# A change to a kernel

A Trainium2 kernel in raw Bass. Each change is traced through the code before it is run; then its result is given, and at the end why.

## The inputs

From the reference program:

~~~python
D_MODEL = 1024
BATCH = 1
SEQ = 256
DEPTH = 1
D_MIX = D_MODEL
D_ATTN = D_MIX // 2
HEAD_DIM_ATTN = 64
N_HEADS_ATTN = D_ATTN // HEAD_DIM_ATTN
D_MLSTM = D_MIX - D_ATTN
HEAD_DIM_MLSTM = 128
N_HEADS_MLSTM = D_MLSTM // HEAD_DIM_MLSTM
IN_SPLITS = (D_ATTN, 2 * D_ATTN, 3 * D_ATTN, 3 * D_ATTN + D_MLSTM, 3 * D_ATTN + 2 * D_MLSTM,
             3 * D_ATTN + 3 * D_MLSTM, 3 * D_ATTN + 3 * D_MLSTM + N_HEADS_MLSTM)
D_IN = 3 * D_ATTN + 3 * D_MLSTM + 2 * N_HEADS_MLSTM
DILATED_BRANCHES = ((128, 1), (512, 4), (2048, 16))
MAX_WINDOW = 2048
Q_BLOCK = 128
CONV_K = 4
MLSTM_CHUNK = 64
N_EXPERTS = 32
TOP_K = 4
D_FF = D_MODEL
SWIGLU_LIMIT = 7.0
SWIGLU_ALPHA = 1.702
EXPERT_BLOCK = 128
EPS = 1e-6
kernel_name = 'hybrid_dilated_attn_mlstm_moe'
_drawn_inputs = setup_inputs
def setup_inputs(seed: int = 0) -> dict:
    key = jax.random.key(seed)
    ks = jax.random.split(key, 20)
    def nrm(k, shape, scale):
        return scale * jax.random.normal(k, shape, jnp.float32)
    L = DEPTH
    return {
        'x': nrm(ks[0], (BATCH, SEQ, D_MODEL), 1.0),
        'norm1_g': 1.0 + nrm(ks[1], (L, D_MODEL), 0.1),
        'w_in': nrm(ks[2], (L, D_MODEL, D_IN), D_MODEL ** -0.5),
        'q_norm_g': 1.0 + nrm(ks[3], (L, HEAD_DIM_ATTN), 0.1),
        'k_norm_g': 1.0 + nrm(ks[4], (L, HEAD_DIM_ATTN), 0.1),
        'conv_w': nrm(ks[5], (L, CONV_K, D_MLSTM), CONV_K ** -0.5),
        'conv_b': nrm(ks[6], (L, D_MLSTM), 0.02),
        'w_mq': nrm(ks[7], (L, N_HEADS_MLSTM, HEAD_DIM_MLSTM, HEAD_DIM_MLSTM), HEAD_DIM_MLSTM ** -0.5),
        'w_mk': nrm(ks[8], (L, N_HEADS_MLSTM, HEAD_DIM_MLSTM, HEAD_DIM_MLSTM), HEAD_DIM_MLSTM ** -0.5),
        'b_igate': nrm(ks[9], (L, N_HEADS_MLSTM), 0.1),
        'b_fgate': jnp.linspace(3.0, 6.0, N_HEADS_MLSTM)[None, :] + nrm(ks[10], (L, N_HEADS_MLSTM), 0.1),
        'mh_norm_g': 1.0 + nrm(ks[11], (L, N_HEADS_MLSTM, HEAD_DIM_MLSTM), 0.1),
        'w_out': nrm(ks[12], (L, D_MIX, D_MODEL), D_MIX ** -0.5),
        'norm2_g': 1.0 + nrm(ks[13], (L, D_MODEL), 0.1),
        'w_router': nrm(ks[14], (L, D_MODEL, N_EXPERTS), D_MODEL ** -0.5),
        'b_router': nrm(ks[15], (L, N_EXPERTS), 0.01),
        'w_gate_up': nrm(ks[16], (L, N_EXPERTS, D_MODEL, 2 * D_FF), D_MODEL ** -0.5),
        'b_gate_up': nrm(ks[17], (L, N_EXPERTS, 2 * D_FF), 0.02),
        'w_down': nrm(ks[18], (L, N_EXPERTS, D_FF, D_MODEL), D_FF ** -0.5),
        'b_down': nrm(ks[19], (L, N_EXPERTS, D_MODEL), 0.02),
    }
def setup_inputs(seed=0):
    import zlib
    import numpy as np
    out = dict(_drawn_inputs(seed))
    spreads = {}
    factors = {'b_igate': 64.0, 'b_gate_up': 5.54, 'b_down': 6.461}
    for name, (base, spread) in spreads.items():
        noise = np.random.default_rng([zlib.crc32(name.encode()), seed]).standard_normal(out[name].shape)
        drawn = base * np.exp(spread * noise) if base else spread * noise
        out[name] = __import__('jax').numpy.asarray(drawn.astype(out[name].dtype))
    for name, factor in factors.items():
        out[name] = (out[name] * factor).astype(out[name].dtype)
    return out
~~~

## The kernel

This version passes the check below. Parts that the changes do not touch are left out, as marked.

~~~python
from contextlib import ExitStack
import numpy as np
import concourse.bass as bass
from concourse import mybir
F32 = mybir.dt.float32
BF16 = mybir.dt.bfloat16
I32 = mybir.dt.int32
U32 = mybir.dt.uint32
ALU = mybir.AluOpType
ACT = mybir.ActivationFunctionType
AX = mybir.AxisListType
P = 128
SEQ = 256
D = 1024
T = SEQ // P
KD = D // P
HALF = D // 2
BANK = 512
HA, DA = 8, 64
HM, DM = 4, 128
TAPS = 4
NE, TOPK = 32, 4
FF = D
CAP = 64
ACC = (2, 3, 4, 5)
TURN = (0, 1, 6, 7)
RUN = 2
DRUN = 4
GUN = KD // RUN
DN = KD // DRUN
KINDS = GUN + DN
PIECES = 12
PIECE = RUN * 2 * FF
LAP = 2
LAPS = 14
LAST = NE - 1 - LAP * LAPS
LOADS_A_LAP = KINDS * LAP // PIECES
TINT = (1, 0)
PAIRS = HA // 2
ROUNDS = SEQ // CAP
LIMIT, ALPHA = 7.0, 1.702
EPS = 1e-6
MASKED = -1e30
TAKEN = 1000.0
SW = P + SEQ
WINS = 4
WARM = (5, 4)
RANK = (ACC[2], 6)
ROWS_AT = (7, ACC[3])
# ... lines 50 to 59 left out
def tint(n):
    return TINT[(n - 1) % LAP]
LOAD_ORDER = [(n, k) for n in range(NE - 2) for k in range(KINDS)] + [(n, k) for n in (NE - 2, NE - 1) for k in range(GUN)] \
    + [(n, GUN + c) for n in (NE - 2, NE - 1) for c in range(DN)]
TURN_OF = {nk: i for i, nk in enumerate(LOAD_ORDER)}
def piece_of(n, k):
    return TURN_OF[n, k] % PIECES
def loads_before(n, k):
    return TURN_OF[n, k] // PIECES
IN_HALVES = (piece_of(2, 0), piece_of(2, 1), piece_of(2, GUN))
PIECE_LOADS = [len(range(s, KINDS * NE, PIECES)) + (s in IN_HALVES) for s in range(PIECES)]
def layer_kernel(nc, x, norm1_g, w_in, q_norm_g, k_norm_g, conv_w, conv_b, w_mq, w_mk, b_igate, b_fgate,
                 mh_norm_g, w_out, norm2_g, w_router, b_router, w_gate_up, b_gate_up, w_down, b_down,
                 attn_bias, out):
    with ExitStack() as ctx:
        def sb(name, shape, dt=F32):
            return ctx.enter_context(nc.sbuf_tensor(name, shape, dt))
        def sem(name):
            return ctx.enter_context(nc.semaphore(name))
        ring = sb("ring", [P, PIECES * PIECE])
        def gu_half(s):
            return ring[:, s * PIECE:(s + 1) * PIECE].rearrange("p (j n) -> p j n", j=RUN)
        def down_piece(s):
            return ring[:, s * PIECE:(s + 1) * PIECE].rearrange("p (k n) -> p k n", k=DRUN)
        win = ring[:, 0:4 * PIECE].rearrange("p (b k n) -> p b k n", b=WINS, k=KD)
        wout = [ring[:, s * PIECE:(s + 1) * PIECE].rearrange("p (k n) -> p k n", k=4) for s in (8, 10)]
# ... lines 86 to 92 left out
        PADW = SEQ + TAPS - 1
# ... lines 94 to 119 left out
        mix_flat = ring[:, 11 * PIECE + KD * SEQ:12 * PIECE]
        mix_t = mix_flat.rearrange("p (k n) -> p k n", k=KD)
        rows_i, rows_f, rows_l, rows_b, ones_r = (mix_flat[0:HM, i * SEQ:(i + 1) * SEQ] for i in range(5))
        late = sb("late", [P, 2 * BANK])
        om = late[:, :].rearrange("p (t n) -> p t n", t=T)
        bdn = late[:, 0:BANK]
        act_t = late[:, 0:BANK]
        y_sb = late[:, BANK:2 * BANK]
        xe_flat = sb("xe_t", [P, BANK])
        xe_t = xe_flat[:, :].rearrange("p (k n) -> p k n", k=KD)
        last_t = xe_flat[:, :]
        slot_i = xe_flat[:, 0:2 * CAP].bitcast(I32)
        expert_i = xe_flat[:, 2 * CAP:2 * CAP + NE].bitcast(I32)
        s_sb = sb("s_sb", [P, len(TINT), SEQ])
        gate_t = s_sb[:, 1, 0:P]
        bgu = sb("bgu", [P, BANK])
        row_of = sb("row_of", [P, CAP])
        pickg = sb("pickg", [P, T, 2 * CAP])
# ... lines 138 to 144 left out
        part_t = gate_buf[:, T * TOPK * NE:T * TOPK * NE + T * P].rearrange("p (t n) -> p t n", t=T)
        sig_buf = sb("sig_g", [P, BANK])
        sig_g = sig_buf[:, :]
        rows_a = sig_buf[0:HM, 0:SEQ]
        squares = sig_buf[:, :]
        if_parts = sig_buf[:, SEQ:2 * SEQ]
        up_buf = sb("up_c", [P, BANK])
# ... lines 152 to 155 left out
        qkg = sb("qkg", [P, 2])
        ident = sb("ident", [P, P])
        ones = sb("ones", [P, P])
        before = s_sb[:, 0, 0:P]
        slot = sb("slot", [P, 2 * CAP])
        expert_no = sb("expert_no", [P, NE])
        vec = sb("vec", [P, ROWS])
# ... lines 163 to 181 left out
        gate = sb("gate", [P, T, NE])
        pos = sb("pos", [P, T, NE])
# ... lines 184 to 186 left out
        bank = [ctx.enter_context(nc.psum_tensor(f"bank{i}", [P, BANK], F32)) for i in range(8)]
# ... lines 188 to 197 left out
        ld_bdn = sem("ld_bdn")
        ld_piece = [sem(f"ld_piece{s}") for s in range(PIECES)]
        ld_last = sem("ld_last")
        ld_bgu = sem("ld_bgu")
        pool_step = sem("pool_step")
        consts = sem("consts")
        dve_step = sem("dve_step")
# ... lines 205 to 217 left out
        z_xm = sem("z_xm")
        z_if = sem("z_if")
        z_v = sem("z_v")
        z_fill = sem("z_fill")
# ... lines 222 to 283 left out
        gates_ready = sem("gates_ready")
        ranks = sem("ranks")
        gate_turned = sem("gate_turned")
        bank6_read = sem("bank6_read")
        pmax_ready = sem("pmax_ready")
        pmax_turned = sem("pmax_turned")
        flag_ready = sem("flag_ready")
        pos_ready = sem("pos_ready")
        picked = sem("picked")
        picked_t0 = sem("picked_t0")
        gathered_q0 = sem("gathered_q0")
        xr_other = sem("xr_other")
        xe_early = sem("xe_early")
# ... lines 297 to 301 left out
        gu_used = sem("gu_used")
        gu_row_used = sem("gu_row_used")
        d_rows_used = sem("d_rows_used")
# ... lines 305 to 311 left out
        slots_turned = sem("slots_turned")
# ... lines 313 to 315 left out
        d_used = sem("d_used")
        y_spread = sem("y_spread")
# ... lines 318 to 321 left out
        BLOCKS = [0, HALF, 3 * HALF, 2 * HALF, 4 * HALF, 5 * HALF]
        def overflow(eng):
            eng.wait_ge(flag_ready, 1)
            return eng.value_load(flag[0:1, 0:1], min_val=0, max_val=1)
        block = ctx.enter_context(nc.Block())
        @block.sync
        def _(sp):
            def load_gu(e, h, s):
                sp.dma_start(gu_half(s), w_gate_up[0, e, h * RUN * P:(h + 1) * RUN * P, :].rearrange("(p j) n -> p j n", j=RUN))\
                    .then_inc(ld_piece[s], 16)
            def load_d(e, c, s, halves=False):
                rows = w_down[0, e, c * DRUN * P:(c + 1) * DRUN * P, :].rearrange("(p j) n -> p j n", j=DRUN)
                if halves:
                    sp.dma_start(down_piece(s)[:, 0:DRUN // 2, :], rows[:, 0:DRUN // 2, :]).then_inc(ld_piece[s], 16)
                    sp.dma_start(down_piece(s)[:, DRUN // 2:DRUN, :], rows[:, DRUN // 2:DRUN, :]).then_inc(ld_last, 16)
                else:
                    sp.dma_start(down_piece(s), rows).then_inc(ld_piece[s], 16)
            def load_win(b):
                sp.dma_start(win[:, b % WINS, :, :], w_in0[:, :, BLOCKS[b]:BLOCKS[b] + HALF]).then_inc(ld_win[b], 16)
# ... lines 341 to 370 left out
            for b in (4, 5):
                sp.wait_ge(z_q, 2 * (b - WINS) + 2)
                load_win(b)
            for b, used, n in ((2, z_xm, 2), (3, z_v, 2), (0, z_fill, 2)):
                sp.wait_ge(used, n)
                load_gu(0, b, b)
                if b == 2:
                    for i in range(4):
                        sp.dma_start(bgu[i * NE:(i + 1) * NE, :], b_gate_up[0, :, i * BANK:(i + 1) * BANK]).then_inc(ld_bgu, 16)
            sp.wait_ge(qkm, 4)
            load_d(0, 0, 4)
            sp.wait_ge(z_fill, 4)
            load_gu(0, 1, 1)
            sp.wait_ge(mix_a, 4)
# ... lines 385 to 392 left out
            sp.wait_ge(mix_m, HM)
            for g in range(2 * T):
                sp.dma_start(bdn[g * NE:(g + 1) * NE, :], b_down[0, :, (g % 2) * BANK:(g % 2 + 1) * BANK]).then_inc(ld_bdn, 16)
            sp.wait_ge(mixed, 4)
            load_d(1, 0, 10)
            sp.wait_ge(logit_parts, T)
            load_d(1, 1, 11)
            def free_of(base, n, k):
                at = TURN_OF[n, k] - PIECES
                m, was = LOAD_ORDER[at]
                if was >= GUN:
                    return d_used, DN * base + DN * m + was - GUN + 1
                return gu_used, GUN * base + GUN * m + was + 1
            def next_gu(base, far, n):
                for h in range(GUN):
                    used, count = free_of(base, n, h)
                    sp.wait_ge(used, count + (GUN if used is gu_used else DN) * far)
                    load_gu(far + n, h, piece_of(n, h))
            def next_d(base, far, n):
                for c in range(DN):
                    used, count = free_of(base, n, GUN + c)
                    sp.wait_ge(used, count + (GUN if used is gu_used else DN) * far)
                    load_d(far + n, c, piece_of(n, GUN + c), n == NE - 1 and c == DN - 1)
            def third(base, round_no):
                n = 2
                for h in range(2):
                    s = piece_of(n, h)
                    rows = w_gate_up[0, n, h * RUN * P:(h + 1) * RUN * P, :].rearrange("(p j) n -> p j n", j=RUN)
                    sp.wait_ge(gu_row_used, 2 * round_no + h + 1)
                    sp.dma_start(gu_half(s)[:, 0:1, :], rows[:, 0:1, :]).then_inc(ld_piece[s], 16)
                    sp.wait_ge(gu_used, GUN * base + h + 1)
                    sp.dma_start(gu_half(s)[:, 1:RUN, :], rows[:, 1:RUN, :]).then_inc(ld_piece[s], 16)
                for h in range(2, GUN):
                    sp.wait_ge(gu_used, GUN * base + h + 1)
                    load_gu(n, h, piece_of(n, h))
                s = piece_of(n, GUN)
                rows = w_down[0, n, 0:DRUN * P, :].rearrange("(p j) n -> p j n", j=DRUN)
                sp.wait_ge(d_rows_used, round_no + 1)
                sp.dma_start(down_piece(s)[:, 0:DRUN // 2, :], rows[:, 0:DRUN // 2, :]).then_inc(ld_piece[s], 16)
                sp.wait_ge(d_used, DN * base + 1)
                sp.dma_start(down_piece(s)[:, DRUN // 2:DRUN, :], rows[:, DRUN // 2:DRUN, :]).then_inc(ld_piece[s], 16)
                sp.wait_ge(d_used, DN * base + DN)
                load_d(n, 1, piece_of(n, GUN + 1))
            def weights(base, round_no):
                third(base, round_no)
                with sp.Fori(0, LAP * (LAPS - 1), LAP) as far:
                    for n in range(3, 3 + LAP):
                        next_gu(base, far, n)
                        next_d(base, far, n)
                for n in range(3 + LAP * (LAPS - 1), NE - 2):
                    next_gu(base, 0, n)
                    next_d(base, 0, n)
                next_gu(base, 0, NE - 2)
                next_gu(base, 0, NE - 1)
                next_d(base, 0, NE - 2)
                next_d(base, 0, NE - 1)
            weights(0, 0)
            more = overflow(sp)
            with sp.If(more > 0):
                with sp.Fori(1, ROUNDS) as r:
# ... lines 453 to 456 left out
                            load_gu(n, h, piece_of(n, h))
                        for c in range(DN):
                            load_d(n, c, piece_of(n, GUN + c))
                    weights(base, r)
            for t in range(T):
                for c in range(2):
                    sp.wait_ge(x_final, 2 * t + c + 1)
                    sp.dma_start(out[0, t * P:(t + 1) * P, c * BANK:(c + 1) * BANK],
                                 xres[:, t, c * BANK:(c + 1) * BANK]).then_inc(stored, 16)
            sp.wait_ge(stored, 16 * 2 * T)
        @block.gpsimd
# ... lines 468 to 498 left out
        def _(act_e):
# ... lines 500 to 650 left out
            def gathered_rows(n, dst):
                act.wait_ge(gathered, n + 1)
                act.activation(dst, bank[7][:, :], ACT.Copy).then_inc(xr_ready, 1)
            act.preload_act_table_set("sigmoid_and_others")
            act.wait_ge(gathered_q0, 1)
            act.activation(up_c[:, 0:SEQ], bank[ROWS_AT[0]][:, 0:SEQ], ACT.Copy).then_inc(xr_ready, 1)
            act.wait_ge(gate_turned, 1)
            act.activation(gate_t, bank[6][:, 0:P], ACT.Copy).then_inc(bank6_read, 1)
            def slots(n, u, src):
                act.wait_ge(slots_turned, n + 1)
                act.activation(s_sb[:, u, :], src[:, 0:SEQ], ACT.Copy).then_inc(slots_ready, 1)
            def sigmoid(n):
                act.wait_ge(gate_cut, n + 1)
                act.activation(sig_g, gate_c, ACT.Sigmoid, scale=ALPHA).then_inc(sig_ready, 1)
            def turned(n, dst, src):
                act.wait_ge(act_turned, n + 1)
                act.activation(dst, src[:, :], ACT.Copy).then_inc(act_t_ready, 1)
            def down(n, src=bank[6]):
                act.wait_ge(d_used, DN * n + DN)
                act.wait_ge(y_spread, n + 1)
                act.activation(y_sb, src[:, :], ACT.Copy).then_inc(bank6_read, 1)
            def expert(n, u):
                slots(n, u, bank[6])
                sigmoid(n)
                gathered_rows(n + 1, y_sb)
                turned(n, act_t, bank[6])
                down(n)
            def experts(base):
                expert(base, tint(0))
                with act.Fori(0, LAPS) as lap:
                    for j in range(1, 1 + LAP):
                        expert(base + LAP * lap + j, tint(j))
                for n in range(NE - LAST, NE - 2):
                    expert(base + n, tint(n))
                n = NE - 2
                slots(base + n, tint(n), bank[6])
                sigmoid(base + n)
                gathered_rows(base + n + 1, y_sb)
                turned(base + n, act_t, bank[6])
                sigmoid(base + n + 1)
                slots(base + n + 1, tint(n + 1), bank[7])
                turned(base + n + 1, last_t, bank[7])
                down(base + n)
                down(base + n + 1, bank[0])
            experts(0)
            more = overflow(act)
            with act.If(more > 0):
                with act.Fori(1, ROUNDS) as r:
# ... lines 699 to 701 left out
        def _(dve):
            steps = [0]
            def step(ins):
                steps[0] += 1
                ins.then_inc(dve_step, 1)
            def settle():
                dve.wait_ge(dve_step, steps[0])
# ... lines 709 to 896 left out
            def take_half(t, at):
                return dve.tensor_scalar(pick[:, t, :], slot[:, 0:CAP], at, rs2[:, t:t + 1], ALU.is_equal, ALU.mult)
            def take(e):
                for t in range(T):
                    ins = take_half(t, pos[:, t, bass.ds(e, 1)])
                ins.then_inc(picked, 1)
            for t in range(T):
                dve.wait_ge(ranks, t + 1)
                take_half(t, bank[RANK[t]][:, 0:1]).then_inc((picked_t0, picked)[t], 1)
            for t in range(T):
                dve.tensor_copy(pos[:, t, :], bank[RANK[t]][:, 0:NE]).then_inc(pos_ready, 1)
            dve.wait_ge(top_exp, T)
            step(dve.reciprocal(gsum[:, :], gsum[:, :]))
            settle()
# ... lines 911 to 945 left out
            def experts(base, flagged=None):
                dve.wait_ge(xr_turned, base + 1)
                if flagged:
                    gained(0, RUN).then_inc(xe_early, 1)
                    gained(RUN, 2 * RUN).then_inc(xe_ready, 1)
                    flagged()
                else:
                    gained().then_inc(xe_ready, 1)
                with dve.Fori(0, NE - 1) as e:
                    expert(e, base + e)
                expert(NE - 1, base + NE - 1, last=True)
            def any_left():
                dve.wait_ge(pos_ready, T)
                dve.tensor_reduce(pmax[:, :], pos[:, :, :], AX.XY, ALU.max).then_inc(pmax_ready, 1)
                dve.wait_ge(gates_ready, 1)
                dve.wait_ge(pmax_turned, 1)
# ... lines 962 to 966 left out
            with dve.If(more > 0):
                with dve.Fori(1, ROUNDS) as r:
                    base = r * NE
                    dve.wait_ge(pickg_ready, base)
                    dve.wait_ge(picked, base)
                    dve.tensor_scalar(pos[:, :, :], pos[:, :, :], -float(CAP), None, ALU.add).then_inc(moved, 1)
                    dve.wait_ge(moved, r)
                    dve.wait_ge(brow_used, base)
# ... lines 975 to 983 left out
        def _(pe):
# ... lines 985 to 1249 left out
            pe.matmul(bank[RANK[1]][:, 0:NE], before, mask[:, 1, :], start=False, stop=True).then_inc(ranks, 1)
            def tinted(base, lap, n):
                pe.wait_ge(gu_read, base + LAP * lap + n + 1)
                biased()
            def gather_first():
                for t in range(T):
                    pe.wait_ge((picked_t0, picked)[t], 1)
                    for q in range(2):
                        for c in range(2):
                            at = c * BANK + q * SEQ
                            mm = pe.matmul(bank[ROWS_AT[q]][c * CAP:(c + 1) * CAP, 0:SEQ], pick[:, t, :], xres[:, t, at:at + SEQ],
                                           start=(t == 0), stop=(t == T - 1), skip_group_check=True)
                        if t == T - 1:
                            mm.then_inc((gathered_q0, gathered)[q], 1)
            def gather(n):
                pe.wait_ge(picked, n + 1)
                for t in range(T):
                    for c in range(2):
                        mm = pe.matmul(bank[7][c * CAP:(c + 1) * CAP, :], pick[:, t, :], xres[:, t, c * BANK:(c + 1) * BANK],
                                       start=(t == 0), stop=(t == T - 1), skip_group_check=True)
                mm.then_inc(gathered, 1)
            def turn_rows(n, src, first=False):
                pe.wait_ge(xr_ready, n + 1)
                runs = src.rearrange("p (q m j) -> p q j m", q=2, j=RUN)
                for b in range(2 * RUN):
                    if first and b == RUN:
                        pe.wait_ge(xr_other, 1)
                    mm = pe.transpose(bank[7][:, b * P:(b + 1) * P], runs[:, b // RUN, b % RUN, :], ident[:, :])
                mm.then_inc(xr_turned, 1)
            def start_sum(t):
                if t == 0:
                    pe.wait_ge(ld_bdn, 16 * 2 * T)
                    pe.wait_ge(bank6_read, 1)
                    pe.wait_ge(x1_ready, 4)
                    pe.wait_ge(top_max, T)
                    pe.wait_ge(flag_ready, 1)
                for g in (2 * t, 2 * t + 1):
                    mm = pe.matmul(bank[ACC[g]][:, :], gate_t[g * NE:(g + 1) * NE, :],
                                   bdn[g * NE:(g + 1) * NE, :], start=True, stop=False, skip_group_check=True)
                if t == T - 1:
                    mm.then_inc(y_spread, 1)
            def spread(n, u, t, done=None):
                pe.wait_ge(bank6_read, n + 2)
                for c in range(2):
                    if done and c:
                        mm.then_inc(done, 1)
                    mm = pe.matmul(bank[ACC[2 * t + c]][:, :], s_sb[c * CAP:(c + 1) * CAP, u, t * P:(t + 1) * P],
                                   y_sb[c * CAP:(c + 1) * CAP, :], start=False, stop=False, skip_group_check=True)
                if done:
                    mm.then_inc(done, 1)
                elif t == T - 1:
                    mm.then_inc(y_spread, 1)
            def turn_gates():
                pe.wait_ge(gates_ready, 1)
                for g in range(2 * T):
                    mm = pe.matmul(bank[6][g * NE:(g + 1) * NE, 0:P], gate[:, g // 2, :], ident[:, :], start=True, stop=True,
                                   skip_group_check=True)
                mm.then_inc(gate_turned, 1)
                pe.wait_ge(pmax_ready, 1)
                pe.transpose(bank[ACC[3]][0:1, 0:P], pmax[:, :], ident[:, :]).then_inc(pmax_turned, 1)
            def gate_up(base, lap, n, round_no, first=False):
                now = base + LAP * lap + n
                if n:
                    tinted(base, lap, n)
                if first:
                    pe.wait_ge(xe_early, 1)
                else:
                    pe.wait_ge(xe_ready, now + 1)
                for k in range(KD):
                    if first and k == RUN:
                        pe.wait_ge(xe_ready, 1)
                    if first and k == 2 * RUN:
                        turn_gates()
                    s = piece_of(n, k // RUN)
                    w = gu_half(s)
                    if k % RUN == 0:
                        halves = int(n >= 2 and s in IN_HALVES)
                        pe.wait_ge(ld_piece[s], 16 * (PIECE_LOADS[s] * round_no + LOADS_A_LAP * lap + loads_before(n, k // RUN) + halves) + 16)
                    for h in range(2):
                        for c in range(2):
                            at = h * FF + c * BANK
                            mm = pe.matmul(bank[h][c * CAP:(c + 1) * CAP, :], xe_t[:, k, :], w[:, k % RUN, at:at + BANK],
                                           start=False, stop=(k == KD - 1), skip_group_check=True)
                    if n == 0 and k in (0, RUN):
                        mm.then_inc(gu_row_used, 1)
                    if k % RUN == RUN - 1:
                        mm.then_inc(gu_used, 1)
            def turn_slots(now, dst):
                pe.wait_ge(pickg_ready, now + 1)
                for t in range(T):
                    mm = pe.transpose(dst[:, t * P:(t + 1) * P], pickg[:, t, :], ident[:, :])
                mm.then_inc(slots_turned, 1)
            def turn_act(now, dst):
                pe.wait_ge(act_ready, now + 1)
                pe.wait_ge(slots_ready, now + 1)
                act_runs = up_c.rearrange("p (m j) -> p j m", j=DRUN)
                for j in range(DRUN):
                    mm = pe.transpose(dst[:, j * P:(j + 1) * P], act_runs[:, j, :], ident[:, :])
                mm.then_inc(act_turned, 1)
            def down(now, lap, n, round_no, turned, dst=bank[6], ks=range(KD)):
                pe.wait_ge(act_t_ready, now + 1)
                for k in ks:
                    s = piece_of(n, GUN + k // DRUN)
                    w = down_piece(s)
                    if k % DRUN == 0:
                        halves = int(n >= 2 and s in IN_HALVES)
                        pe.wait_ge(ld_piece[s], 16 * (PIECE_LOADS[s] * round_no + LOADS_A_LAP * lap + loads_before(n, GUN + k // DRUN) + halves) + 16)
                    if n == NE - 1 and k == KD - DRUN // 2:
                        pe.wait_ge(ld_last, 16 * round_no + 16)
                    at = (k % DRUN) * P + (k // DRUN) * CAP
                    for c in range(2):
                        mm = pe.matmul(dst[c * CAP:(c + 1) * CAP, :], turned[:, at:at + CAP], w[:, k % DRUN, c * BANK:(c + 1) * BANK],
                                       start=(k == 0), stop=(k == KD - 1), skip_group_check=True)
                    if n == 0 and k == DRUN // 2 - 1:
                        mm.then_inc(d_rows_used, 1)
                    if k % DRUN == DRUN - 1:
                        mm.then_inc(d_used, 1)
            def expert(base, lap, n, round_no, meanwhile=None):
                now = base + LAP * lap + n
                gate_up(base, lap, n, round_no, meanwhile is not None)
                pe.wait_ge(bank6_read, now + 1)
                turn_slots(now, bank[6])
                for t in range(T):
                    if meanwhile:
                        meanwhile(t)
                    else:
                        spread(now - 1, tint(n - 1 if n else NE - 1), t)
                gather(now + 1)
                turn_act(now, bank[6])
                turn_rows(now + 1, y_sb)
                down(now, lap, n, round_no, act_t)
            def last_two(base, round_no):
                n = NE - 2
                now = base + n
                gate_up(base, 0, n, round_no)
                pe.wait_ge(bank6_read, now + 1)
                turn_slots(now, bank[6])
                for t in range(T):
                    spread(now - 1, tint(n - 1), t)
                gather(now + 1)
                turn_act(now, bank[6])
                turn_rows(now + 1, y_sb)
                gate_up(base, 0, n + 1, round_no)
                turn_slots(now + 1, bank[7])
                down(now, 0, n, round_no, act_t, ks=range(DRUN))
                turn_act(now + 1, bank[7])
                down(now, 0, n, round_no, act_t, ks=range(DRUN, KD))
                down(now + 1, 0, n + 1, round_no, last_t, bank[0], range(DRUN))
                for t in range(T):
                    spread(now, tint(n), t)
                down(now + 1, 0, n + 1, round_no, last_t, bank[0], range(DRUN, KD))
            def experts(base, round_no, meanwhile=None):
                expert(base, 0, 0, round_no, meanwhile)
                with pe.Fori(0, LAPS) as lap:
                    for n in range(1, 1 + LAP):
                        expert(base, lap, n, round_no)
                for n in range(NE - LAST, NE - 2):
                    expert(base, 0, n, round_no)
                last_two(base, round_no)
            gather_first()
            turn_rows(0, up_c, first=True)
            experts(0, 0, start_sum)
            more = overflow(pe)
            with pe.If(more > 0):
                with pe.Fori(1, ROUNDS) as r:
                    pe.wait_ge(bank6_read, r * NE + 1)
                    gather(r * NE)
                    tinted(r * NE, 0, 0)
                    turn_rows(r * NE, up_c)
                    experts(r * NE, r)
                pe.wait_ge(bank6_read, ROUNDS * NE + 1)
            for t in range(T):
                spread(NE - 1, tint(NE - 1), t, acc_final)
_INS = ['x', 'norm1_g', 'w_in', 'q_norm_g', 'k_norm_g', 'conv_w', 'conv_b', 'w_mq', 'w_mk', 'b_igate', 'b_fgate',
        'mh_norm_g', 'w_out', 'norm2_g', 'w_router', 'b_router', 'w_gate_up', 'b_gate_up', 'w_down', 'b_down']
def kernel(**inputs):
# ... lines 1426 to 1430 left out
    for name, a in given:
        arrays[f"in_{name}"] = a
        args.append(nc.dram_tensor(f"in_{name}", a.shape, mybir.dt.from_np(a.dtype), kind="ExternalInput").ap())
    args.append(nc.dram_tensor("out", (1, SEQ, D), F32, kind="ExternalOutput").ap())
# ... lines 1435 to 1438 left out
~~~

## The check

Each version is built for the chip and then run in the instruction-level simulator with its race detector on. The run must end, and the outputs must be finite and agree with the reference within bounds. A version can fail by a data race, a semaphore race, a deadlock, NaN or inf, wrong values, a read of memory that it has not written, or a refusal by the build. The simulator fills memory that was never written with NaN and refuses most reads of bytes that still belong to an earlier tile.

## Change 1, to the kernel above

~~~diff
--- before.py
+++ after.py
@@ -33,7 +33,6 @@
 PIECE = RUN * 2 * FF
 LAP = 2
 LAPS = 14
-LAST = NE - 1 - LAP * LAPS
 LOADS_A_LAP = KINDS * LAP // PIECES
 TINT = (1, 0)
 PAIRS = HA // 2
@@ -66,8 +65,8 @@
     return TURN_OF[n, k] % PIECES
 def loads_before(n, k):
     return TURN_OF[n, k] // PIECES
-IN_HALVES = (piece_of(2, 0), piece_of(2, 1), piece_of(2, GUN))
-PIECE_LOADS = [len(range(s, KINDS * NE, PIECES)) + (s in IN_HALVES) for s in range(PIECES)]
+MORE_PARTS = {piece_of(2, 0): 1, piece_of(2, 1): 1, piece_of(2, GUN): 2, piece_of(2, GUN + 1): 1}
+PIECE_LOADS = [len(range(s, KINDS * NE, PIECES)) + MORE_PARTS.get(s, 0) for s in range(PIECES)]
 def layer_kernel(nc, x, norm1_g, w_in, q_norm_g, k_norm_g, conv_w, conv_b, w_mq, w_mk, b_igate, b_fgate,
                  mh_norm_g, w_out, norm2_g, w_router, b_router, w_gate_up, b_gate_up, w_down, b_down,
                  attn_bias, out):
@@ -79,6 +78,8 @@
         ring = sb("ring", [P, PIECES * PIECE])
         def gu_half(s):
             return ring[:, s * PIECE:(s + 1) * PIECE].rearrange("p (j n) -> p j n", j=RUN)
+        def gu_flat(s):
+            return ring[:, s * PIECE:(s + 1) * PIECE]
         def down_piece(s):
             return ring[:, s * PIECE:(s + 1) * PIECE].rearrange("p (k n) -> p k n", k=DRUN)
         win = ring[:, 0:4 * PIECE].rearrange("p (b k n) -> p b k n", b=WINS, k=KD)
@@ -120,8 +121,9 @@
         mix_flat = ring[:, 11 * PIECE + KD * SEQ:12 * PIECE]
         mix_t = mix_flat.rearrange("p (k n) -> p k n", k=KD)
         rows_i, rows_f, rows_l, rows_b, ones_r = (mix_flat[0:HM, i * SEQ:(i + 1) * SEQ] for i in range(5))
-        late = sb("late", [P, 2 * BANK])
-        om = late[:, :].rearrange("p (t n) -> p t n", t=T)
+        late = sb("late", [P, 3 * BANK])
+        om = late[:, 0:2 * BANK].rearrange("p (t n) -> p t n", t=T)
+        gate_row = late[:, BANK:3 * BANK]
         bdn = late[:, 0:BANK]
         act_t = late[:, 0:BANK]
         y_sb = late[:, BANK:2 * BANK]
@@ -131,7 +133,6 @@
         slot_i = xe_flat[:, 0:2 * CAP].bitcast(I32)
         expert_i = xe_flat[:, 2 * CAP:2 * CAP + NE].bitcast(I32)
         s_sb = sb("s_sb", [P, len(TINT), SEQ])
-        gate_t = s_sb[:, 1, 0:P]
         bgu = sb("bgu", [P, BANK])
         row_of = sb("row_of", [P, CAP])
         pickg = sb("pickg", [P, T, 2 * CAP])
@@ -145,6 +146,7 @@
         part_t = gate_buf[:, T * TOPK * NE:T * TOPK * NE + T * P].rearrange("p (t n) -> p t n", t=T)
         sig_buf = sb("sig_g", [P, BANK])
         sig_g = sig_buf[:, :]
+        act_t0 = sig_buf[:, :]
         rows_a = sig_buf[0:HM, 0:SEQ]
         squares = sig_buf[:, :]
         if_parts = sig_buf[:, SEQ:2 * SEQ]
@@ -156,6 +158,7 @@
         qkg = sb("qkg", [P, 2])
         ident = sb("ident", [P, P])
         ones = sb("ones", [P, P])
+        gate_t = ones[:, :]
         before = s_sb[:, 0, 0:P]
         slot = sb("slot", [P, 2 * CAP])
         expert_no = sb("expert_no", [P, NE])
@@ -198,6 +201,7 @@
         ld_bdn = sem("ld_bdn")
         ld_piece = [sem(f"ld_piece{s}") for s in range(PIECES)]
         ld_last = sem("ld_last")
+        ld_ahead = sem("ld_ahead")
         ld_bgu = sem("ld_bgu")
         pool_step = sem("pool_step")
         consts = sem("consts")
@@ -284,13 +288,12 @@
         gates_ready = sem("gates_ready")
         ranks = sem("ranks")
         gate_turned = sem("gate_turned")
+        gate_t_ready = sem("gate_t_ready")
         bank6_read = sem("bank6_read")
         pmax_ready = sem("pmax_ready")
         pmax_turned = sem("pmax_turned")
         flag_ready = sem("flag_ready")
-        pos_ready = sem("pos_ready")
         picked = sem("picked")
-        picked_t0 = sem("picked_t0")
         gathered_q0 = sem("gathered_q0")
         xr_other = sem("xr_other")
         xe_early = sem("xe_early")
@@ -371,12 +374,21 @@
             for b in (4, 5):
                 sp.wait_ge(z_q, 2 * (b - WINS) + 2)
                 load_win(b)
-            for b, used, n in ((2, z_xm, 2), (3, z_v, 2), (0, z_fill, 2)):
-                sp.wait_ge(used, n)
-                load_gu(0, b, b)
-                if b == 2:
-                    for i in range(4):
-                        sp.dma_start(bgu[i * NE:(i + 1) * NE, :], b_gate_up[0, :, i * BANK:(i + 1) * BANK]).then_inc(ld_bgu, 16)
+            def pair_rows(e, h):
+                return w_gate_up[0, e, h * RUN * P:(h + 1) * RUN * P, :].rearrange("(p j) n -> p (j n)", j=RUN)
+            def load_ahead():
+                sp.dma_start(gu_flat(GUN - 1)[:, 0:FF], pair_rows(2, GUN - 1)[:, 0:FF]).then_inc(ld_ahead, 16)
+            def load_rest(e):
+                sp.dma_start(gu_flat(GUN - 1)[:, FF:PIECE], pair_rows(e, GUN - 1)[:, FF:PIECE]).then_inc(ld_piece[GUN - 1], 16)
+            sp.wait_ge(z_xm, 2)
+            load_gu(0, 2, 2)
+            for i in range(4):
+                sp.dma_start(bgu[i * NE:(i + 1) * NE, :], b_gate_up[0, :, i * BANK:(i + 1) * BANK]).then_inc(ld_bgu, 16)
+            sp.wait_ge(z_v, 2)
+            load_rest(0)
+            load_ahead()
+            sp.wait_ge(z_fill, 2)
+            load_gu(0, 0, 0)
             sp.wait_ge(qkm, 4)
             load_d(0, 0, 4)
             sp.wait_ge(z_fill, 4)
@@ -393,6 +405,7 @@
             sp.wait_ge(mix_m, HM)
             for g in range(2 * T):
                 sp.dma_start(bdn[g * NE:(g + 1) * NE, :], b_down[0, :, (g % 2) * BANK:(g % 2 + 1) * BANK]).then_inc(ld_bdn, 16)
+            sp.dma_start(gate_row, pair_rows(0, GUN - 1)[:, 0:FF]).then_inc(ld_bdn, 16)
             sp.wait_ge(mixed, 4)
             load_d(1, 0, 10)
             sp.wait_ge(logit_parts, T)
@@ -413,7 +426,7 @@
                     used, count = free_of(base, n, GUN + c)
                     sp.wait_ge(used, count + (GUN if used is gu_used else DN) * far)
                     load_d(far + n, c, piece_of(n, GUN + c), n == NE - 1 and c == DN - 1)
-            def third(base, round_no):
+            def third(base, round_no, later):
                 n = 2
                 for h in range(2):
                     s = piece_of(n, h)
@@ -422,19 +435,25 @@
                     sp.dma_start(gu_half(s)[:, 0:1, :], rows[:, 0:1, :]).then_inc(ld_piece[s], 16)
                     sp.wait_ge(gu_used, GUN * base + h + 1)
                     sp.dma_start(gu_half(s)[:, 1:RUN, :], rows[:, 1:RUN, :]).then_inc(ld_piece[s], 16)
-                for h in range(2, GUN):
-                    sp.wait_ge(gu_used, GUN * base + h + 1)
-                    load_gu(n, h, piece_of(n, h))
-                s = piece_of(n, GUN)
-                rows = w_down[0, n, 0:DRUN * P, :].rearrange("(p j) n -> p j n", j=DRUN)
-                sp.wait_ge(d_rows_used, round_no + 1)
-                sp.dma_start(down_piece(s)[:, 0:DRUN // 2, :], rows[:, 0:DRUN // 2, :]).then_inc(ld_piece[s], 16)
-                sp.wait_ge(d_used, DN * base + 1)
-                sp.dma_start(down_piece(s)[:, DRUN // 2:DRUN, :], rows[:, DRUN // 2:DRUN, :]).then_inc(ld_piece[s], 16)
-                sp.wait_ge(d_used, DN * base + DN)
-                load_d(n, 1, piece_of(n, GUN + 1))
-            def weights(base, round_no):
-                third(base, round_no)
+                sp.wait_ge(gu_used, GUN * base + GUN - 1)
+                load_gu(n, GUN - 2, piece_of(n, GUN - 2))
+                sp.wait_ge(gu_used, GUN * base + GUN)
+                if later:
+                    load_ahead()
+                load_rest(n)
+                at = 0
+                for c, cuts in ((0, (0, 1, 2, DRUN)), (1, (0, 2, DRUN))):
+                    s = piece_of(n, GUN + c)
+                    rows = w_down[0, n, c * DRUN * P:(c + 1) * DRUN * P, :].rearrange("(p j) n -> p j n", j=DRUN)
+                    for lo, hi in zip(cuts, cuts[1:]):
+                        if hi < DRUN:
+                            at += 1
+                            sp.wait_ge(d_rows_used, 3 * round_no + at)
+                        else:
+                            sp.wait_ge(d_used, DN * base + c + 1)
+                        sp.dma_start(down_piece(s)[:, lo:hi, :], rows[:, lo:hi, :]).then_inc(ld_piece[s], 16)
+            def weights(base, round_no, later=False):
+                third(base, round_no, later)
                 with sp.Fori(0, LAP * (LAPS - 1), LAP) as far:
                     for n in range(3, 3 + LAP):
                         next_gu(base, far, n)
@@ -457,7 +476,7 @@
                             load_gu(n, h, piece_of(n, h))
                         for c in range(DN):
                             load_d(n, c, piece_of(n, GUN + c))
-                    weights(base, r)
+                    weights(base, r, True)
             for t in range(T):
                 for c in range(2):
                     sp.wait_ge(x_final, 2 * t + c + 1)
@@ -654,8 +673,6 @@
             act.preload_act_table_set("sigmoid_and_others")
             act.wait_ge(gathered_q0, 1)
             act.activation(up_c[:, 0:SEQ], bank[ROWS_AT[0]][:, 0:SEQ], ACT.Copy).then_inc(xr_ready, 1)
-            act.wait_ge(gate_turned, 1)
-            act.activation(gate_t, bank[6][:, 0:P], ACT.Copy).then_inc(bank6_read, 1)
             def slots(n, u, src):
                 act.wait_ge(slots_turned, n + 1)
                 act.activation(s_sb[:, u, :], src[:, 0:SEQ], ACT.Copy).then_inc(slots_ready, 1)
@@ -665,23 +682,28 @@
             def turned(n, dst, src):
                 act.wait_ge(act_turned, n + 1)
                 act.activation(dst, src[:, :], ACT.Copy).then_inc(act_t_ready, 1)
-            def down(n, src=bank[6]):
+            def down(n, src=bank[6], first=False):
                 act.wait_ge(d_used, DN * n + DN)
-                act.wait_ge(y_spread, n + 1)
+                if not first:
+                    act.wait_ge(y_spread, n)
                 act.activation(y_sb, src[:, :], ACT.Copy).then_inc(bank6_read, 1)
-            def expert(n, u):
+            def expert(n, u, dst=act_t, first=False):
                 slots(n, u, bank[6])
                 sigmoid(n)
                 gathered_rows(n + 1, y_sb)
-                turned(n, act_t, bank[6])
-                down(n)
-            def experts(base):
-                expert(base, tint(0))
+                turned(n, dst, bank[6])
+                down(n, first=first)
+            def gates_turned():
+                act.wait_ge(gate_turned, 1)
+                act.activation(gate_t, bank[6][:, SEQ:SEQ + P], ACT.Copy).then_inc(gate_t_ready, 1)
+            def experts(base, first=False):
+                expert(base, tint(0), act_t0, first)
+                if first:
+                    gates_turned()
+                expert(base + 1, tint(1))
                 with act.Fori(0, LAPS) as lap:
-                    for j in range(1, 1 + LAP):
+                    for j in range(2, 2 + LAP):
                         expert(base + LAP * lap + j, tint(j))
-                for n in range(NE - LAST, NE - 2):
-                    expert(base + n, tint(n))
                 n = NE - 2
                 slots(base + n, tint(n), bank[6])
                 sigmoid(base + n)
@@ -692,7 +714,7 @@
                 turned(base + n + 1, last_t, bank[7])
                 down(base + n)
                 down(base + n + 1, bank[0])
-            experts(0)
+            experts(0, True)
             more = overflow(act)
             with act.If(more > 0):
                 with act.Fori(1, ROUNDS) as r:
@@ -902,9 +924,9 @@
                 ins.then_inc(picked, 1)
             for t in range(T):
                 dve.wait_ge(ranks, t + 1)
-                take_half(t, bank[RANK[t]][:, 0:1]).then_inc((picked_t0, picked)[t], 1)
+                take_half(t, bank[RANK[t]][:, 0:1]).then_inc(picked, 1)
             for t in range(T):
-                dve.tensor_copy(pos[:, t, :], bank[RANK[t]][:, 0:NE]).then_inc(pos_ready, 1)
+                step(dve.tensor_copy(pos[:, t, :], bank[RANK[t]][:, 0:NE]))
             dve.wait_ge(top_exp, T)
             step(dve.reciprocal(gsum[:, :], gsum[:, :]))
             settle()
@@ -955,7 +977,7 @@
                     expert(e, base + e)
                 expert(NE - 1, base + NE - 1, last=True)
             def any_left():
-                dve.wait_ge(pos_ready, T)
+                settle()
                 dve.tensor_reduce(pmax[:, :], pos[:, :, :], AX.XY, ALU.max).then_inc(pmax_ready, 1)
                 dve.wait_ge(gates_ready, 1)
                 dve.wait_ge(pmax_turned, 1)
@@ -968,7 +990,7 @@
                 with dve.Fori(1, ROUNDS) as r:
                     base = r * NE
                     dve.wait_ge(pickg_ready, base)
-                    dve.wait_ge(picked, base)
+                    dve.wait_ge(picked, base + 1)
                     dve.tensor_scalar(pos[:, :, :], pos[:, :, :], -float(CAP), None, ALU.add).then_inc(moved, 1)
                     dve.wait_ge(moved, r)
                     dve.wait_ge(brow_used, base)
@@ -1253,7 +1275,7 @@
                 biased()
             def gather_first():
                 for t in range(T):
-                    pe.wait_ge((picked_t0, picked)[t], 1)
+                    pe.wait_ge(picked, t + 1)
                     for q in range(2):
                         for c in range(2):
                             at = c * BANK + q * SEQ
@@ -1262,7 +1284,7 @@
                         if t == T - 1:
                             mm.then_inc((gathered_q0, gathered)[q], 1)
             def gather(n):
-                pe.wait_ge(picked, n + 1)
+                pe.wait_ge(picked, n + 2)
                 for t in range(T):
                     for c in range(2):
                         mm = pe.matmul(bank[7][c * CAP:(c + 1) * CAP, :], pick[:, t, :], xres[:, t, c * BANK:(c + 1) * BANK],
@@ -1278,18 +1300,16 @@
                 mm.then_inc(xr_turned, 1)
             def start_sum(t):
                 if t == 0:
-                    pe.wait_ge(ld_bdn, 16 * 2 * T)
-                    pe.wait_ge(bank6_read, 1)
+                    pe.wait_ge(ld_bdn, 16 * (2 * T + 1))
+                    pe.wait_ge(gate_t_ready, 1)
                     pe.wait_ge(x1_ready, 4)
                     pe.wait_ge(top_max, T)
                     pe.wait_ge(flag_ready, 1)
                 for g in (2 * t, 2 * t + 1):
-                    mm = pe.matmul(bank[ACC[g]][:, :], gate_t[g * NE:(g + 1) * NE, :],
-                                   bdn[g * NE:(g + 1) * NE, :], start=True, stop=False, skip_group_check=True)
-                if t == T - 1:
-                    mm.then_inc(y_spread, 1)
+                    pe.matmul(bank[ACC[g]][:, :], gate_t[g * NE:(g + 1) * NE, :],
+                              bdn[g * NE:(g + 1) * NE, :], start=True, stop=False, skip_group_check=True)
             def spread(n, u, t, done=None):
-                pe.wait_ge(bank6_read, n + 2)
+                pe.wait_ge(bank6_read, n + 1)
                 for c in range(2):
                     if done and c:
                         mm.then_inc(done, 1)
@@ -1302,9 +1322,10 @@
             def turn_gates():
                 pe.wait_ge(gates_ready, 1)
                 for g in range(2 * T):
-                    mm = pe.matmul(bank[6][g * NE:(g + 1) * NE, 0:P], gate[:, g // 2, :], ident[:, :], start=True, stop=True,
+                    mm = pe.matmul(bank[6][g * NE:(g + 1) * NE, SEQ:SEQ + P], gate[:, g // 2, :], ident[:, :], start=True, stop=True,
                                    skip_group_check=True)
                 mm.then_inc(gate_turned, 1)
+            def turn_pmax():
                 pe.wait_ge(pmax_ready, 1)
                 pe.transpose(bank[ACC[3]][0:1, 0:P], pmax[:, :], ident[:, :]).then_inc(pmax_turned, 1)
             def gate_up(base, lap, n, round_no, first=False):
@@ -1319,16 +1340,22 @@
                     if first and k == RUN:
                         pe.wait_ge(xe_ready, 1)
                     if first and k == 2 * RUN:
-                        turn_gates()
+                        turn_pmax()
                     s = piece_of(n, k // RUN)
                     w = gu_half(s)
                     if k % RUN == 0:
-                        halves = int(n >= 2 and s in IN_HALVES)
-                        pe.wait_ge(ld_piece[s], 16 * (PIECE_LOADS[s] * round_no + LOADS_A_LAP * lap + loads_before(n, k // RUN) + halves) + 16)
+                        parts = MORE_PARTS.get(s, 0) if n >= 2 else 0
+                        pe.wait_ge(ld_piece[s], 16 * (PIECE_LOADS[s] * round_no + LOADS_A_LAP * lap + loads_before(n, k // RUN) + parts) + 16)
+                    apart = first and k == KD - RUN
+                    if apart:
+                        pe.wait_ge(ld_bdn, 16 * (2 * T + 1))
+                    if n == 2 and k == KD - RUN:
+                        pe.wait_ge(ld_ahead, 16 * round_no + 16)
                     for h in range(2):
                         for c in range(2):
                             at = h * FF + c * BANK
-                            mm = pe.matmul(bank[h][c * CAP:(c + 1) * CAP, :], xe_t[:, k, :], w[:, k % RUN, at:at + BANK],
+                            rows = gate_row[:, at:at + BANK] if apart and h == 0 else w[:, k % RUN, at:at + BANK]
+                            mm = pe.matmul(bank[h][c * CAP:(c + 1) * CAP, :], xe_t[:, k, :], rows,
                                            start=False, stop=(k == KD - 1), skip_group_check=True)
                     if n == 0 and k in (0, RUN):
                         mm.then_inc(gu_row_used, 1)
@@ -1352,37 +1379,54 @@
                     s = piece_of(n, GUN + k // DRUN)
                     w = down_piece(s)
                     if k % DRUN == 0:
-                        halves = int(n >= 2 and s in IN_HALVES)
-                        pe.wait_ge(ld_piece[s], 16 * (PIECE_LOADS[s] * round_no + LOADS_A_LAP * lap + loads_before(n, GUN + k // DRUN) + halves) + 16)
+                        parts = MORE_PARTS.get(s, 0) if n >= 2 else 0
+                        pe.wait_ge(ld_piece[s], 16 * (PIECE_LOADS[s] * round_no + LOADS_A_LAP * lap + loads_before(n, GUN + k // DRUN) + parts) + 16)
                     if n == NE - 1 and k == KD - DRUN // 2:
                         pe.wait_ge(ld_last, 16 * round_no + 16)
                     at = (k % DRUN) * P + (k // DRUN) * CAP
                     for c in range(2):
                         mm = pe.matmul(dst[c * CAP:(c + 1) * CAP, :], turned[:, at:at + CAP], w[:, k % DRUN, c * BANK:(c + 1) * BANK],
                                        start=(k == 0), stop=(k == KD - 1), skip_group_check=True)
-                    if n == 0 and k == DRUN // 2 - 1:
+                    if n == 0 and k in (0, 1, DRUN + 1):
                         mm.then_inc(d_rows_used, 1)
                     if k % DRUN == DRUN - 1:
                         mm.then_inc(d_used, 1)
-            def expert(base, lap, n, round_no, meanwhile=None):
+            def expert(base, lap, n, round_no):
                 now = base + LAP * lap + n
-                gate_up(base, lap, n, round_no, meanwhile is not None)
-                pe.wait_ge(bank6_read, now + 1)
+                gate_up(base, lap, n, round_no)
+                pe.wait_ge(bank6_read, now)
                 turn_slots(now, bank[6])
                 for t in range(T):
-                    if meanwhile:
-                        meanwhile(t)
-                    else:
-                        spread(now - 1, tint(n - 1 if n else NE - 1), t)
+                    spread(now - 1, tint(n - 1 if n else NE - 1), t)
                 gather(now + 1)
                 turn_act(now, bank[6])
                 turn_rows(now + 1, y_sb)
-                down(now, lap, n, round_no, act_t)
+                down(now, lap, n, round_no, act_t if n else act_t0)
+            def first_expert():
+                gate_up(0, 0, 0, 0, True)
+                turn_slots(0, bank[6])
+                gather(1)
+                turn_act(0, bank[6])
+                turn_rows(1, y_sb)
+                down(0, 0, 0, 0, act_t0)
+            def second_expert():
+                gate_up(0, 0, 1, 0)
+                pe.wait_ge(bank6_read, 1)
+                turn_gates()
+                turn_slots(1, bank[6])
+                gather(2)
+                for t in range(T):
+                    start_sum(t)
+                for t in range(T):
+                    spread(0, tint(0), t)
+                turn_act(1, bank[6])
+                turn_rows(2, y_sb)
+                down(1, 0, 1, 0, act_t)
             def last_two(base, round_no):
                 n = NE - 2
                 now = base + n
                 gate_up(base, 0, n, round_no)
-                pe.wait_ge(bank6_read, now + 1)
+                pe.wait_ge(bank6_read, now)
                 turn_slots(now, bank[6])
                 for t in range(T):
                     spread(now - 1, tint(n - 1), t)
@@ -1398,26 +1442,29 @@
                 for t in range(T):
                     spread(now, tint(n), t)
                 down(now + 1, 0, n + 1, round_no, last_t, bank[0], range(DRUN, KD))
-            def experts(base, round_no, meanwhile=None):
-                expert(base, 0, 0, round_no, meanwhile)
+            def experts(base, round_no, first=False):
+                if first:
+                    first_expert()
+                    second_expert()
+                else:
+                    expert(base, 0, 0, round_no)
+                    expert(base, 0, 1, round_no)
                 with pe.Fori(0, LAPS) as lap:
-                    for n in range(1, 1 + LAP):
+                    for n in range(2, 2 + LAP):
                         expert(base, lap, n, round_no)
-                for n in range(NE - LAST, NE - 2):
-                    expert(base, 0, n, round_no)
                 last_two(base, round_no)
             gather_first()
             turn_rows(0, up_c, first=True)
-            experts(0, 0, start_sum)
+            experts(0, 0, True)
             more = overflow(pe)
             with pe.If(more > 0):
                 with pe.Fori(1, ROUNDS) as r:
-                    pe.wait_ge(bank6_read, r * NE + 1)
+                    pe.wait_ge(bank6_read, r * NE)
                     gather(r * NE)
                     tinted(r * NE, 0, 0)
                     turn_rows(r * NE, up_c)
                     experts(r * NE, r)
-                pe.wait_ge(bank6_read, ROUNDS * NE + 1)
+                pe.wait_ge(bank6_read, ROUNDS * NE)
             for t in range(T):
                 spread(NE - 1, tint(NE - 1), t, acc_final)
 _INS = ['x', 'norm1_g', 'w_in', 'q_norm_g', 'k_norm_g', 'conv_w', 'conv_b', 'w_mq', 'w_mk', 'b_igate', 'b_fgate',
~~~

### Trace

1. The hunks in order.
 - `LAST` goes. `MORE_PARTS` replaces `IN_HALVES` and feeds `PIECE_LOADS`. `gu_flat` views a ring piece.
 - `late` grows from 2 to 3 banks, and `gate_row` is `late[:, BANK:3 * BANK]`.
 - `gate_t` moves from `s_sb` to `ones`. `act_t0` aliases `sig_buf`.
 - `ld_ahead` and `gate_t_ready` are new. `pos_ready` and `picked_t0` go.
 - sync: piece 3 is loaded by `load_rest(0)` and `load_ahead()`, `gate_row` on `ld_bdn`, and `third` cuts the down pieces finer.
 - ScalarE: the gate copy moves after expert 0's `down`, the `y_spread` wait becomes `n`, expert 1 is peeled, and the loop runs 2 to 29.
 - VectorE: `picked` takes two increments at the start, and the `pos` copies use `step`.
 - TensorE: `turn_gates` is split from `turn_pmax`, `first_expert` and `second_expert` are new, and the `bank6_read` thresholds drop by one.

2. Ring counts. `KINDS` = 6, so expert 0 uses pieces 0-5, expert 1 uses 6-11, expert 2 uses 0-5 and expert 3 uses 6-11. `MORE_PARTS` = {0:1, 1:1, 4:2, 5:1}.
 - Expert 2 on piece 4 waits 16*(0+1+2)+16 = 64. One load plus the three cuts (0-1, 1-2, 2-4) gives 64.
 - Lap 13, n=2 is expert 28: 16*(13+1+2)+16 = 272 on piece 4, which is 15 full loads plus two extra parts.
 - Expert 31's first piece is turn 184, piece 4: 16*(15+2)+16 = 288 = 16*18 = 16 * `PIECE_LOADS[4]`.
 These counts agree.

3. Does splitting piece 3 leave expert 0 reading expert 2's bytes? `load_ahead` fills columns 0:FF, which is k=6, h=0. There `rows = gate_row[...] if apart and h == 0`. Everything else of the piece comes from `load_rest(0)`, waited as `ld_piece[3]` >= 16. Expert 2 waits 32 there and `ld_ahead` >= 16. Later rounds pass `later=True`, so `ld_ahead` reaches 16*(r+1). `third` overwrites the rest only after `gu_used` >= 4. Closed by these waits.

4. `gate_row` is loaded after `mix_m` >= `HM`, and it covers the t=1 half of `om`. The readers of `om` are left out, so this stays unjudged. Its reader waits `ld_bdn` >= 80, from four `bdn` loads plus one. The next writer of those bytes is ScalarE's `gathered_rows(1, y_sb)`, which waits `gathered` >= 2, set by `gather(1)` after `gate_up` in TensorE order. The Trainium skill's TensorE page says matmuls complete in program order, so that overwrite is ordered.

5. Space: `late` adds 2 KiB per partition. Lines holding other allocations and `ROWS` are left out, so a total cannot be formed.

6. `act_t0` on `sig_buf`: ScalarE writes it after `act_turned` >= 1, behind `act_ready`. The VectorE reads of `sig_g` lie in the left-out `expert`. The next `sigmoid` follows `down(0)`, which waits `d_used` >= 2, so TensorE's reads of `act_t0` have ended. `act_t`/`bdn` is next written for expert 1 after `act_turned` >= 2, behind `start_sum` in TensorE order.

7. Counters.
 - `picked`: 2 at the start, and `gather(1)` waits 3, the first `take`. Round 1 waits 33 = 2 + 31.
 - `bank6_read`: `down(n)` brings it to n+1, so `spread(n)` waits n+1 and expert `now` waits `now`. Both fit.
 - `y_spread`: `spread(n)` brings it to n+1, and `down(n)` waits n, meaning `spread(n-1)` has ended.
 - `d_rows_used`: k in 0, 1, 5 gives three a round, matching `3 * round_no + at`.
 - `tint`: 0 gives 0, 1 gives 1, 2 gives 0, 31 gives 1.

8. Bank 6 at first use. `first_expert` issues `turn_slots(0, bank[6])` with no `bank6_read` wait. Could VectorE still be copying ranks out of bank 6? `turn_pmax` at k=4 waits `pmax_ready`, which follows `settle()` over the `pos` copies. That order holds.

9. Bank 6 in `second_expert`: `turn_gates()` then `turn_slots(1, bank[6])`. The gate matmuls write columns 256:384 and increment `gate_turned`. ScalarE then runs `act.activation(gate_t, bank[6][:, SEQ:SEQ + P], ACT.Copy)`. Does TensorE hold its transposes into `bank[6]` columns 0:256 until that read ends? `turn_slots` waits only `pickg_ready` >= 2. `gate_t_ready` is first waited in `start_sum`, after `turn_slots` and `gather(2)`. The Trainium skill's PSUM page says a TensorE write and a ScalarE read on one bank and quadrant collide even at disjoint columns. Both span all 128 partitions. `pickg_ready` comes from VectorE, whose `expert` lines are left out, but no printed line gives VectorE the end of the gate copy. This is a bank conflict that the printed waits do not prevent.

10. `y_sb` in `second_expert`. The ordinary `expert` issues its spreads, then `gather(now + 1)`. Here the order is `gather(2)`, `start_sum`, `spread(0, ...)`, `turn_act(1, ...)`.
 - `spread(0)` reads `y_sb[c * CAP:(c + 1) * CAP, :]`, expert 0's down result, after `bank6_read` >= 1.
 - ScalarE for expert 1 runs `slots(1)` (`slots_turned` >= 2), `sigmoid(1)` (`gate_cut` >= 2), then `gathered_rows(2, y_sb)`, waiting `gathered` >= 3.
 - `gathered` counts 1 from `gather_first`, 2 from `gather(1)`, 3 from `gather(2)`. The third arrives before TensorE issues `spread(0)`.
 So the write of expert 2's rows into `y_sb` is released while the four spread matmuls still have to read it.

11. Could another wait close step 10? The spread's only signal is `y_spread`, incremented on its last matmul. ScalarE waits for it in `down(1)`, after `gathered_rows(2, y_sb)`. `act_turned` also comes after the write in ScalarE order. `gate_cut` is set by unseen VectorE lines, but the gate values come from `gate_up`, earlier in TensorE order, and no printed line makes VectorE wait for `y_spread`. `xr_ready` >= 3 is waited in `turn_rows(2)`, behind the spreads, so it orders the opposite direction. The write and the reads are unordered. If the write wins, expert 0's contribution is computed from token rows.

12. Weighing. The counts show no hang: ScalarE's `gate_t_ready` copy follows `down(0)` and needs only `gate_turned`, which TensorE issues after `bank6_read` >= 1. The two unordered pairs lie on the round-0 path taken on every run: the bank 6 gate copy against `turn_slots(1)`, and `gathered_rows(2, y_sb)` against `spread(0)`. Wrong values would be a consequence of the second. The unseen `om` readers and the space total are lesser risks. The forecast is that the race detector stops this version in expert 1, on bank 6 or on `y_sb`.

Verdict before the run: it fails with a data race (chance of passing: 5 in 100).

### Result

The version failed with a data race.

~~~text
PsumBankConflict: PSUM bank conflict (core 0): Activation READ(bank6) and the earlier PE WRITE(bank6) both use PSUM bank 6, partitions 0-31, and nothing orders them: the earlier instruction is PE instruction #457 and engine Activation is only synchronized with PE instructions through #455.
Prior Instruction I-2150 :  PE Matmult out=[dt.float32@bank6_set+128:[[512, 128], [1, 128]]] in=[dt.float32@ident_set:[[128, 128], [1, 128]], dt.float32@pickg_set+128:[[256, 128], [1, 128]]] start_tensor_calc=True stop_tensor_calc=True is_transpose=True tile_size=(128, 128) tile_position=(0, 0)  update:S[slots_turned]++1
Current Instruction I-859 : ACT Activation wait:S[gate_turned]>=1 out=[dt.float32@ones_set:[[128, 128], [1, 128]]] in=[dt.float32@bank6_set+256:[[512, 128], [1, 128]], 0, 1, 0] func=ActivationFunctionType.Copy  update:S[gate_t_ready]++1
~~~

## Trying a fix

Step 9 found it: Activation I-859, released by `gate_turned`, reads `bank6_set+256` while PE #457, from `turn_slots(1, bank[6])`, writes bank 6; synchronization reaches only #455. `gate_t_ready` must precede `turn_slots`. Steps 10 and 11 also require `gather(2)` after `spread(0)`, as in `expert`.

~~~diff
--- before.py
+++ after.py
@@ -1414,10 +1414,11 @@
                 pe.wait_ge(bank6_read, 1)
                 turn_gates()
+                pe.wait_ge(gate_t_ready, 1)
                 turn_slots(1, bank[6])
+                for t in range(T):
+                    start_sum(t)
+                for t in range(T):
+                    spread(0, tint(0), t)
                 gather(2)
-                for t in range(T):
-                    start_sum(t)
-                for t in range(T):
-                    spread(0, tint(0), t)
                 turn_act(1, bank[6])
                 turn_rows(2, y_sb)
~~~

The gate copy now ends before TensorE reuses bank 6, and the third `gathered` count follows the spread reads of `y_sb`. No cycle appears: ScalarE needs only `gate_turned`, already issued, and `gathered_rows(2, y_sb)` still precedes `turn_rows(2, y_sb)`. Counts and space are unchanged. Left-out readers of `ones`, `om` and `sig_g` remain the main risk, since the first fault may have hidden one; passing is the likelier outcome. Chance of passing: 77 in 100.

The patched version passed the check.

The run confirms that the patched order passes; it was not run on a chip. The added wait cures the bank 6 conflict. Moving `gather(2)` behind the spreads closes the `y_sb` pair of steps 10 and 11, which no run tested alone. The patch gives up two overlaps: TensorE stands at the gate copy before `turn_slots(1, bank[6])`, and `gather(2)` no longer precedes `start_sum`. The same wait left in `start_sum` is now redundant.

## Why change 1 failed

Disjoint columns do not separate two engines in PSUM: the check's rule, shared by the Trainium skill's PSUM page, goes by bank and 32-partition quadrant. In the earlier passing kernel the gate copy incremented `bank6_read`, and `expert` waited `bank6_read` >= 1 before `turn_slots`. For `y_sb`, `expert` kept `gather(now + 1)` behind the spreads.

A chip is exposed too: the page measured such overlaps raising `PSUM_COLLISION` and returning wrong data to readers. Whether these two overlap in time there was not tested.

The trace in hindsight. Step 9 decided it, with the reported pair and the wait that comes too late. The message settles the doubt left there: no unseen VectorE wait orders the gate copy before the transposes.

The second fault of steps 10 and 11 is not in the message, and the patched version mends it together with the first, so no run confirms or refutes it alone. It rests on printed waits, except for the VectorE lines that step 11 could not see.

Steps 4, 5, 6, 8 and 11 leaned partly on left-out lines. The `om` readers and the space total gave no trouble in the patched version, nor did the left-out readers of `ones` and `sig_g` that the forecast feared.

To carry over. When accesses of two engines to one PSUM bank and 32-partition quadrant are moved, check that some chain of waits still orders each pair, even at disjoint columns. When a producer is moved ahead of the reads of a buffer that its consumer overwrites, check that some wait still orders the overwrite after those reads.
